# Two decoder blocks: attention and retention, state-space mixer, feed-forward, state caches

A Trainium2 kernel in raw Bass, and a series of changes to it. Each change is traced through the code, then its result is given.

The sync engine streams weight chunks into eight `raw` slots. The scalar engine splits each chunk into a high part in three `hi` slots, the vector engine adds the low part, and the PE multiplies them against the split activations `xh` and `xl` into four PSUM banks `acc`. `split_loop` runs the splits `LOOK` = 2 chunks ahead and evacuates each panel of four output tiles, with the counts `used`, `acc_done`, `hi_done`, `lo_done` and `drained` ordering the engines. Between these phases come the attention, retention and state-space parts, which work in `acc`, `aux` and shared work buffers, and the GPSIMD queue loads and stores states by DMA. Every cross-engine order is written by hand as a semaphore wait.

## The inputs

The reference program's inputs, by name, type and shape:

~~~text
x_prompt: float32 [1, 256, 2048]
x_sample: float32 [8, 1, 2048]
cache_k: float32 [1, 20, 128, 8, 128]
cache_v: float32 [1, 20, 128, 8, 128]
page_table: int32 [8, 2]
state_ret: float32 [1, 8, 8, 128, 256]
state_ssm: float32 [1, 8, 64, 64, 128]
state_ssm_conv: float32 [1, 8, 3, 6144]
state_ffn_conv: float32 [2, 8, 2, 11264]
ln1_g: float32 [2, 2048]
ln1_b: float32 [2, 2048]
ln2_g: float32 [2, 2048]
ln2_b: float32 [2, 2048]
w_in_ab: float32 [1, 2048, 9216]
w_out_ab: float32 [1, 3072, 2048]
sb_bias: float32 [1, 8]
w_in_ssd: float32 [1, 2048, 10304]
conv_w_ssd: float32 [1, 4, 6144]
conv_b_ssd: float32 [1, 6144]
dt_bias: float32 [1, 64]
a_log: float32 [1, 64]
d_skip: float32 [1, 64]
norm_w_ssd: float32 [1, 4096]
w_out_ssd: float32 [1, 4096, 2048]
w_up: float32 [2, 2048, 11264]
conv_w_ffn: float32 [2, 3, 11264]
conv_b_ffn: float32 [2, 11264]
w_down: float32 [2, 5632, 2048]
~~~

## The kernel

This version passes the check below. Parts that the changes do not touch are left out, as marked.

~~~python
from contextlib import ExitStack
import math
import numpy as np
import concourse.bass as bass
from concourse import mybir
F32 = mybir.dt.float32
F32R = mybir.dt.float32r
I32 = mybir.dt.int32
ALU = mybir.AluOpType
ACT = mybir.ActivationFunctionType
AX = mybir.AxisListType
P = 128
D = 2048
SEQ = 256
NB = 8
T = SEQ + NB
KT = D // P
H = 8
DEPTH = 2
PAST = 256
PAGE = 128
NPG = PAST // PAGE
NPHYS = 20
FF = 11 * D // 4
FT = FF // P
SSM_IN = 2 * D
XST = SSM_IN // P
G = 8
CT = XST + 2 * G
NH = 64
HD = 64
ALPHA = float((2 * DEPTH) ** 0.25)
EPS = 1e-5
SCALE = float(128 ** -0.5)
GAMMA = [1.0 - 2.0 ** (-5.0 - h) for h in range(H)]
QA, VR, KA, VA, QR, KR = 0, 8, 24, 32, 40, 48
AB_TILES = 56
BM, CM, XS = 0, 8, 16
CK = 4
CN = 4
CW = CK * CN * P
NRAW = 8
NHI = 3
LOOK = 2
class Step:
    def __init__(self, base, reg=None):
        self.base, self.reg = base, reg
    def at(self, times, plus):
        fixed = self.base * times + plus
        return fixed if self.reg is None else self.reg * times + fixed
    def next(self):
        return Step(self.base + 1, self.reg)
class Phase:
    def __init__(self, name, iters, panels, kc, ring):
        self.name, self.iters, self.panels, self.kc, self.ring = name, iters, panels, kc, ring
        self.body = panels * kc
    def place(self, before):
        self.chunk0, self.panel0, self.acc0 = before
# ... lines 59 to 80 left out
    def previous(slots):
        last, out = {}, []
        for n, s in enumerate(slots):
            out.append(last.get(s, -1))
            last[s] = n
        return out
    return {ph.name: ph for ph in phases}, phases, c, uses, previous(raw), previous(hi)
PHASES, ORDER, CHUNKS, USES, RAW_PREV, HI_PREV = plan()
CONST = {}
def const_layout():
    at = 0
    for name, width in (("ident", P), ("ones", P), ("upper", P), ("rot", P), ("mask", 384), ("cap", 384),
                        ("cosq", T), ("sinq", T), ("cosk", T), ("sink", T), ("decay", H * 384),
                        ("tend", 2 * H), ("mask2", 384)):
        CONST[name] = (at, at + width)
        at += width
    return at
CONST_W = const_layout()
def constants():
    c = np.zeros((P, CONST_W), np.float32)
    def put(name, a):
        c[:, CONST[name][0]:CONST[name][1]] = a
# ... lines 103 to 111 left out
    key = np.concatenate([np.tile(j[:, None], (1, 256)), np.tile(j[:, None] + 128, (1, 128))], 1)
# ... lines 113 to 130 left out
PARAM = {}
# ... lines 132 to 139 left out
PARAM_W = param_layout()
OUT_SHAPES = {
    "y": (P, KT, T), "kv": (P, 2 * H, T), "retp": (P, H, 256), "rets": (NB, P, H * 256),
    "ssmp": (P, XST, P), "ssms": (NB, P, SSM_IN),
    "sconv": (P, CT, 11), "sconv_old": (P, CT, 2, NB), "fconv": (DEPTH, P, 2 * FT, 10),
    "fconv_old": (DEPTH, P, 2 * FT, NB),
}
SIGNALS = (
    "att_in", "cd_p", "cd_ready", "consts_in", "conv_base", "conv_silu", "conv_tap", "dt_a", "dt_c", "ffn_out",
    "ffn_state_in", "ffn_sum", "ffn_tile", "g_arg", "g_bc", "g_bt", "g_btc", "g_cb", "g_cbm", "g_e", "g_inv",
    "g_n", "g_out", "g_sq", "g_sqrt", "g_ss", "g_ssc", "g_st", "g_stc", "g_w", "g_x", "g_xt", "g_yd", "g_yh",
    "g_z", "gate_in", "gate_out", "kv_out", "ln_a", "ln_cen", "ln_d", "ln_mean", "ln_norm", "ln_rstd", "ln_sq",
    "ln_sqrt", "ln_sqsum", "ln_sum", "ln_var", "mask_in", "page_in0", "page_in1", "page_in2", "page_used",
    "pages_in", "rn_a", "rn_b", "rn_inv", "rn_sq", "rn_sqrt", "rn_sum", "rot_c", "rot_done", "rot_m", "rot_p",
    "rs_in0", "rs_in1", "rs_km", "rs_new", "rs_o", "rs_out0", "rs_out1", "rs_t", "rs_tc", "rs_y", "rs_yc",
    "rt_k", "rt_out", "rt_p", "rt_s", "rt_st", "rt_stc", "rt_t", "rt_v", "rt_y", "rt_yc", "sb_L", "sb_arg",
    "sb_cap", "sb_e", "sb_incl", "sb_lf", "sb_m", "sb_na", "sb_part", "sb_vs", "sb_vt", "sb_w", "sb_y",
    "sb_ycopy", "sbz", "sbz_s", "sconv_in", "sconv_out", "sm_t", "small_set", "ss_h", "ss_in0", "ss_in1",
    "ss_in2", "ss_n", "ss_o", "ss_out0", "ss_out1", "ss_out2", "ss_t", "ss_x", "ss_y", "ss_ya", "ss_yd",
    "ssd_sum", "x_back", "x_hi", "x_in", "x_lo", "x_out", "y_out", "z_in",
)
def build(nc, d):
    ctx = ExitStack()
    def sb(name, shape, dt=F32):
        return ctx.enter_context(nc.sbuf_tensor(name, shape, dt))
    def sem(name):
        return ctx.enter_context(nc.semaphore(name))
    with ctx:
        NHB = 3
        with nc.sbuf_tensor("lo", [P, NRAW, CW], F32R) as lo:
            pass
        raw = sb("raw", [P, NRAW, CW])
        with nc.sbuf_tensor("work", [P, 3 * KT * T], F32) as work:
# ... lines 173 to 188 left out
        def par_of(name):
            return par[:, PARAM[name][0]:PARAM[name][1]]
# ... lines 191 to 212 left out
        acc = [ctx.enter_context(nc.psum_tensor(f"acc{n}", [P, 512], F32)) for n in range(4)]
        aux = [ctx.enter_context(nc.psum_tensor(f"aux{n}", [P, 512], F32)) for n in range(4)]
# ... lines 215 to 240 left out
        NPB = 3
# ... lines 242 to 307 left out
        def obank(h):
            return acc[h // 2][:, (h % 2) * 256:(h % 2) * 256 + 256]
        def row_of(n, rows):
            return ident[0:rows, n:n + 1].to_broadcast([rows, P])
# ... lines 312 to 317 left out
        R = {n: sem(n) for n in SIGNALS}
        block = ctx.enter_context(nc.Block())
        def chunk_of(ph, i, j):
            return i.at(ph.body, ph.chunk0 + j)
        def load_chunk(eng, ph, i, j):
            n = ph.chunk0 + i.base * ph.body + j
            if RAW_PREV[n] >= 0:
                eng.wait_ge(used, i.at(ph.body, RAW_PREV[n] + 1 - i.base * ph.body))
            c, s = chunk_of(ph, i, j), j % NRAW
            src = d["w"][c] if isinstance(c, int) else d["w"][bass.ds(c, 1)].rearrange("a p f -> (a p) f")
            eng.dma_start(raw[:, s, :], src).then_inc(landed[s], 16)
        def fill(ph, i, j):
            n = ph.chunk0 + j
            per = USES[n + ph.body] - USES[n] if ph.iters > 1 else 0
            return i.at(16 * per, 16 * USES[n])
        def hi_wait(ph, i, j):
            if i.reg is None:
                c = chunk_of(ph, i, j)
                back = c - HI_PREV[c] if HI_PREV[c] >= 0 else None
            else:
                back = min(n - HI_PREV[n] for n in (ph.chunk0 + k * ph.body + j for k in range(ph.iters))
                           if HI_PREV[n] >= 0)
            if back is None:
                return None
            if ph.ring:
                back = min(back, 3)
            back = min(back, ph.chunk0 + i.base * ph.body + j + 1)
            return i.at(ph.body, ph.chunk0 + j + 1 - back)
        def split_hi(act, ph, i, j, src):
            act.wait_ge(landed[j % NRAW], fill(ph, i, j))
            w = hi_wait(ph, i, j)
            if w is not None:
                act.wait_ge(used, w)
            if ph.ring:
                kc, s = j % ph.kc, j % 4
                act.activation(xh[:, CK * s:CK * s + CK, :], src[:, CK * kc:CK * kc + CK, :], ACT.Copy)
            act.activation(hi[:, j % NHI, :], raw[:, j % NRAW, :], ACT.Copy).then_inc(hi_done, 1)
        def split_lo(dve, ph, i, j, src):
            dve.wait_ge(hi_done, i.at(ph.body, ph.chunk0 + j + 1))
            if ph.ring:
                kc, s = j % ph.kc, j % 4
# ... lines 359 to 362 left out
        def split_loop(eng, ph, split, src, evac, first=0, end=None):
            end = ph.iters if end is None else end
            if first == 0:
                for j in range(min(LOOK, ph.body * ph.iters)):
                    split(eng, ph, Step(0), j, src)
            def body(i, last):
                since = Step(i.base - first, i.reg)
                for j in range(ph.body):
                    n = j + LOOK
                    if n < ph.body:
                        split(eng, ph, i, n, src)
                    elif not last:
                        split(eng, ph, i.next(), n - ph.body, src)
                    if j % ph.kc == ph.kc - 1:
                        evac(eng, ph, i, j // ph.kc, since.at(ph.panels, j // ph.kc))
            stop = end - 1 if end == ph.iters else end
            if stop > first:
                with eng.Fori(0, stop - first) as r:
                    body(Step(first, r), False)
            if end == ph.iters:
                body(Step(end - 1), True)
        def wait_acc(eng, ph, i, pb, n):
            if n < 3:
                eng.wait_ge(acc_done, i.at(3 * ph.panels, ph.acc0 + 3 * pb + n + 1))
            else:
                eng.wait_ge(used, i.at(ph.body, ph.chunk0 + pb * ph.kc + ph.kc))
        def products(pe, ph):
            def body(i):
                for j in range(ph.body):
                    pb, kc = j // ph.kc, j % ph.kc
                    pe.wait_ge(lo_done, i.at(ph.body, ph.chunk0 + j + 1))
                    s, r = j % NHI, j % NRAW
                    for n in range(CN):
                        if kc == 0:
                            pe.wait_ge(drained, i.at(4 * ph.panels, 4 * (ph.panel0 + pb) + n + 1))
                        for k in range(CK):
                            a = (j % 4 if ph.ring else kc) * CK + k
                            w = slice((k * CN + n) * P, (k * CN + n + 1) * P)
                            out = acc[n][:, 0:T]
                            pe.matmul(out, hi[:, s, w], xh[:, a, :], start=kc == 0 and k == 0, stop=False)
                            pe.matmul(out, hi[:, s, w], xl[:, a, :], start=False, stop=False)
                            m = pe.matmul(out, lo[:, r, w], xh[:, a, :], start=False,
                                          stop=kc == ph.kc - 1 and k == CK - 1)
                        if n < 3 and kc == ph.kc - 1:
                            m.then_inc(acc_done, 1)
                    m.then_inc(used, 1)
            with pe.Fori(0, ph.iters) as r:
                body(Step(0, r))
        @block.sync
        def _(sp):
            sp.dma_start(x_[:, :], d["x"]).then_inc(R["x_in"], 16)
            for ph in ORDER:
                for j in range(ph.body):
                    load_chunk(sp, ph, Step(0), j)
                if ph.iters > 1:
                    with sp.Fori(0, ph.iters - 1) as r:
                        for j in range(ph.body):
                            load_chunk(sp, ph, Step(1, r), j)
        @block.gpsimd
        def _(pool):
# ... lines 423 to 446 left out
            def ret_store(b):
                pool.wait_ge(R["rs_new"], H * (b + 1))
                pool.dma_start(d["rets"][b].rearrange("p (h e) -> p h e", h=H), s0buf[b % 2])\
                    .then_inc(R[f"rs_out{b % 2}"], 16)
# ... lines 451 to 467 left out
            def ffn(layer):
                pool.wait_ge(used, PHASES[f"up{layer}"].chunk0)
                if layer == 0:
                    pool.wait_ge(R["kv_out"], 16)
                else:
                    pool.wait_ge(R["sconv_out"], 32)
                pool.dma_start(fst, d["fst"][layer]).then_inc(R["ffn_state_in"], 16)
                up = PHASES[f"up{layer}"]
                pool.wait_ge(drained, 4 * (up.panel0 + up.iters * up.panels) + 4)
                pool.wait_ge(R["ffn_state_in"], 16 * (layer + 1))
                pool.dma_start(d["fconv"][layer], fnew).then_inc(R["ffn_out"], 16)
                pool.dma_start(d["fconv_old"][layer], fst[:, :, 1, :]).then_inc(R["ffn_out"], 16)
# ... lines 480 to 497 left out
            def state_load(u):
                b, half = u // 2, u % 2
                if u >= NHB:
                    pool.wait_ge(R["ss_y"], u - NHB + 1)
                    pool.wait_ge(R[f"ss_out{u % NHB}"], 16 * (u // NHB))
                pool.dma_start(hbuf[u % NHB], d["ssm0"][b][:, half * 2048:half * 2048 + 2048])\
                    .then_inc(R[f"ss_in{u % NHB}"], 16)
# ... lines 505 to 521 left out
            pool.wait_ge(R["ss_ya"], 1)
            pool.wait_ge(R["gate_out"], 16 * 12)
            for g in range(G):
                if g >= 1:
                    pool.wait_ge(R["g_z"], g)
                pool.dma_start(zg, d["gate"][:, 4 * g:4 * g + 4, :]).then_inc(R["z_in"], 16)
                pool.wait_ge(R["g_stc"], g + 1)
                pool.dma_start(d["ssmp"][:, 4 * g:4 * g + 4, :], hst).then_inc(R["g_out"], 16)
            pool.wait_ge(R["g_n"], XST)
            pool.wait_ge(R["g_out"], 16 * G)
            pool.dma_start(x_[:, :], d["xsave"]).then_inc(R["x_back"], 16)
            ffn(1)
            pool.wait_ge(R["ln_a"], 4 * (KT // 2))
            pool.wait_ge(R["ln_d"], 4 * (KT // 2))
            pool.dma_start(d["y"], x_[:, :]).then_inc(R["y_out"], 16)
            pool.wait_ge(R["y_out"], 16)
            pool.wait_ge(R["ffn_out"], 64)
            pool.wait_ge(R["rt_out"], 16)
            pool.wait_ge(R["kv_out"], 16)
        @block.scalar
        def _(act):
            a = act.activation
            def apart(eng):
                eng.wait_ge(R["consts_in"], 32)
            def copy_tiles(eng, ph, i, pb, q):
                for n in range(CN):
                    wait_acc(eng, ph, i, pb, n)
                    apart(eng)
                    t = q * CN + n
                    dst = pt[:, t, :] if isinstance(t, int) else pt[:, bass.ds(t, 1), :].rearrange("p a n -> p (a n)")
                    a(dst, acc[n][:, 0:T], ACT.Copy).then_inc(drained, 1)
            def gate_tiles(base):
                def evac(eng, ph, i, pb, q):
                    eng.wait_ge(R["gate_out"], q * 16 + base * 16)
                    for n in range(CN):
                        wait_acc(eng, ph, i, pb, n)
                        a(stage[:, n, :], acc[n][:, 0:T], ACT.Silu).then_inc(drained, 1)
                return evac
            def conv_base(w, bias, dst, silu):
                def evac(eng, ph, i, pb, q):
                    for n in range(CN):
                        wait_acc(eng, ph, i, pb, n)
                        apart(eng)
                        ch = q * CN + n
                        col = (lambda v: v[:, ch:ch + 1] if isinstance(ch, int) else v[:, bass.ds(ch, 1)])
                        a(dst(q, n), acc[n][:, 0:T], ACT.Identity, bias=col(bias), scale=col(w))\
                            .then_inc(R["conv_base"], 1)
                    eng.wait_ge(drained, i.at(4 * ph.panels, 4 * (ph.panel0 + pb) + 8))
                    a(small[:, 2:3], small[:, 1:2], ACT.Silu)
                    silu(q)
                return evac
            act.wait_ge(R["x_in"], 16)
            a(xh[:, :, :], x, ACT.Copy).then_inc(R["x_hi"], 1)
            act.wait_ge(R["consts_in"], 32)
            act.wait_ge(R["small_set"], 2)
            ab = PHASES["ab"]
            split_loop(act, ab, split_hi, None, copy_tiles, 0, 7)
            split_loop(act, ab, split_hi, None, gate_tiles(0), 7, 9)
            act.wait_ge(R["att_in"], 16)
            def sb_z(h):
# ... lines 582 to 588 left out
                if h >= 2:
                    act.wait_ge(R["sb_y"], h - 1)
                a(vtok[h % 2][:, 0, :], bk[2][:, 0:256], ACT.Copy).then_inc(R["sb_vs"], 1)
            def sb_softplus(h, n=384):
                e = temps[h % 2][1][:, 0:n]
                act.wait_ge(R["sb_na"], h + 1)
                a(e, e, ACT.Exp).then_inc(R["sb_e"], 1)
                act.wait_ge(R["sb_e"], h + 1)
                a(e, e, ACT.Ln, bias=one_col).then_inc(R["sb_L"], 1)
            def sb_weight(h, n=384):
                e = temps[h % 2][1][:, 0:n]
                act.wait_ge(R["sb_cap"], h + 1)
                a(e, e, ACT.Exp).then_inc(R["sb_w"], 1)
            def sb_out(h):
                act.wait_ge(R["sb_y"], h + 1)
                a(pt[:, QA + h, 0:SEQ], banks[h % 2][3][:, 0:SEQ], ACT.Copy).then_inc(R["sb_ycopy"], 1)
# ... lines 605 to 649 left out
            def norm(l, split):
                act.wait_ge(R["ln_cen"], l + 1)
                a(lsq, x, ACT.Square).then_inc(R["ln_sq"], 1)
                act.wait_ge(R["ln_var"], l + 1)
                a(lrt, aux[1][:, 0:T], ACT.Sqrt, bias=eps_col, scale=1.0 / D).then_inc(R["ln_sqrt"], 1)
                act.wait_ge(R["ln_norm"], l + 1)
                for t in range(KT // 2):
                    a(x[:, t, :], x[:, t, :], ACT.Identity, bias=lnb[:, l, t:t + 1], scale=lng[:, l, t:t + 1])\
                        .then_inc(R["ln_a"], 1)
                if split:
                    act.wait_ge(R["ln_d"], (l + 1) * (KT // 2))
                    act.wait_ge(R["ln_a"], (l + 1) * (KT // 2))
                    a(xh[:, :, :], x, ACT.Copy).then_inc(R["x_hi"], 1)
            def no_evac(eng, ph, i, pb, q):
                pass
            def ffn(layer):
                up, down = PHASES[f"up{layer}"], PHASES[f"down{layer}"]
                def silu(q):
                    a(stage[:, 0:2, :], stage[:, 0:2, :], ACT.Silu).then_inc(R["conv_silu"], 1)
                base = conv_base(fcw[:, layer, 2, :], fcb[:, layer, :], lambda q, n: stage[:, n, :], silu)
                def evac(eng, ph, i, pb, q):
                    eng.wait_ge(R["ffn_tile"], q + layer * (FT // 2))
                    base(eng, ph, i, pb, q)
                act.wait_ge(R["ffn_sum"], 3 * (layer + 1))
                split_loop(act, up, split_hi, None, evac)
                act.wait_ge(R["ffn_tile"], (layer + 1) * (FT // 2))
                split_loop(act, down, split_hi, pt, no_evac)
            act.wait_ge(R["rn_b"], 1)
            act.wait_ge(R["sb_ycopy"], H + 1)
            split_loop(act, PHASES["out_ab"], split_hi, pt, no_evac)
            norm(0, True)
            ffn(0)
            norm(1, True)
            split_loop(act, PHASES["dt"], split_hi, None, no_evac)
            act.wait_ge(used, PHASES["dt"].chunk0 + 1)
            a(dtraw[:, :], acc[0][0:NH, 0:T], ACT.Identity, bias=par_of("dtb")[0:NH, :]).then_inc(drained, 4)
            def xbc_tile(q, n):
                t = q * CN + n
                return pt[:, t, :] if isinstance(t, int) else pt[:, bass.ds(t, 1), :].rearrange("p a n -> p (a n)")
            def xbc_silu(q):
                v = pt[:, q * CN:q * CN + CN, :] if isinstance(q, int) else pt[:, bass.ds(q * CN, CN), :]
                a(v, v, ACT.Silu).then_inc(R["conv_silu"], 1)
            act.wait_ge(R["ssd_sum"], 5)
            split_loop(act, PHASES["ssd"], split_hi, None, conv_base(scw[:, 3, :], scb, xbc_tile, xbc_silu), 0, 6)
            split_loop(act, PHASES["ssd"], split_hi, None, gate_tiles(4), 6, 10)
            act.wait_ge(R["dt_c"], 1)
            a(dte[0:NH, :], dte[0:NH, :], ACT.Exp).then_inc(R["dt_a"], 1)
            act.wait_ge(R["dt_a"], 1)
            a(dte[0:NH, :], dte[0:NH, :], ACT.Ln, bias=one_col[0:NH, :]).then_inc(R["dt_a"], 1)
            a(acol[0:NH, :], par_of("alog")[0:NH, :], ACT.Exp).then_inc(R["dt_a"], 1)
            act.wait_ge(R["dt_c"], 4)
            a(wendT[0:NH, :], cumT[0:NH, :], ACT.Exp, bias=cumT[0:NH, SEQ - 1:SEQ], scale=-1.0).then_inc(R["dt_a"], 1)
            a(cdT[0:NH, :], dA[0:NH, SEQ:T], ACT.Exp).then_inc(R["dt_a"], 1)
            def head_decay(n):
                act.wait_ge(R["g_arg"], n + 1)
                a(esb[n % 2], esb[n % 2], ACT.Exp).then_inc(R["g_e"], 1)
            for g in range(G):
                act.wait_ge(R["g_bt"], g + 1)
                if g == 0:
                    act.wait_ge(R["z_in"], 16)
                a(btok, aux[1][:, 0:256].rearrange("p (c s) -> p c s", c=2), ACT.Copy).then_inc(R["g_btc"], 1)
                for k in range(8):
                    head_decay(8 * g + k)
                act.wait_ge(R["g_st"], g + 1)
                if g >= 1:
                    act.wait_ge(R["g_out"], 16 * g)
                a(hst, aux[0][:, :].rearrange("p (t s) -> p t s", t=4), ACT.Copy).then_inc(R["g_stc"], 1)
                act.wait_ge(R["g_z"], g + 1)
                a(gsq, pt[:, XS + 4 * g:XS + 4 * g + 4, :], ACT.Square).then_inc(R["g_sq"], 1)
            act.wait_ge(R["g_ssc"], G)
            a(gsum, gsum, ACT.Sqrt).then_inc(R["g_sqrt"], 1)
            act.wait_ge(R["g_n"], XST)
            act.wait_ge(R["g_out"], 16 * G)
            split_loop(act, PHASES["out_ssd"], split_hi, pt[:, XS:XS + XST, :], no_evac)
            norm(2, True)
            ffn(1)
            norm(3, False)
        @block.vector
        def _(dve):
            tt, ts, stt = dve.tensor_tensor, dve.tensor_scalar, dve.scalar_tensor_tensor
            def no_evac(eng, ph, i, pb, q):
                pass
            def residual(ph_name):
                def evac(eng, ph, i, pb, q):
                    for n in range(CN):
                        wait_acc(eng, ph, i, pb, n)
                        t = q * CN + n
                        v = x[:, t, :] if isinstance(t, int) else x[:, bass.ds(t, 1), :].rearrange("p a n -> p (a n)")
                        stt(v, v, ALPHA, acc[n][:, 0:T], ALU.mult, ALU.add).then_inc(drained, 1)
                return evac
            def taps(w, sums, new, tap0, conv0, dst, width, after):
                def evac(eng, ph, i, pb, q):
                    for n in range(CN):
                        ch = q * CN + n
                        one = (lambda v: v[:, ch:ch + 1] if isinstance(ch, int) else v[:, bass.ds(ch, 1)])
                        row = (lambda v: v[:, ch, :] if isinstance(ch, int)
                               else v[:, bass.ds(ch, 1), :].rearrange("p a n -> p (a n)"))
                        eng.wait_ge(R["conv_base"], q * CN + (conv0 + n + 1))
                        y, h = dst(q, n), acc[n]
                        tap = tap0 + n * (width - 2)
                        dve.tensor_copy(row(new), h[:, T - NB - (width - 1):T])
                        tt(y[:, SEQ:T], y[:, SEQ:T], row(sums), ALU.add)
                        for k in range(1, width):
                            if k > 1:
                                eng.wait_ge(R["conv_tap"], q * (CN * (width - 2)) + (tap + k - 1))
                            ins = stt(y[:, k:SEQ], h[:, 0:SEQ - k], one(w[:, width - 1 - k, :]), y[:, k:SEQ],
                                      ALU.mult, ALU.add)
                            ins.then_inc(R["conv_tap"] if k < width - 1 else drained, 1)
                    after(eng, ph, i, pb, q)
                return evac
            dve.memset(small[:, 0:1], EPS).then_inc(R["small_set"], 1)
            dve.memset(small[:, 1:8], 1.0).then_inc(R["small_set"], 1)
            for n in range(4):
                dve.memset(acc[n][:, :], 0.0).then_inc(drained, 1)
            dve.wait_ge(R["x_hi"], 1)
            tt(xl[:, :, :], x, xh[:, :, :].bitcast(F32), ALU.subtract).then_inc(R["x_lo"], 1)
            split_loop(dve, PHASES["ab"], split_lo, None, no_evac)
            dve.wait_ge(R["att_in"], 16)
            dve.wait_ge(drained, 4 * PHASES["out_ab"].panel0 + 4)
            for m in range(2 * H):
                tile = pt[:, QR + m, :]
                cos, sin = (trig[:, 0, :], trig[:, 1, :]) if m < H else (trig[:, 2, :], trig[:, 3, :])
                t = temps[m % 2][0][:, 0:T]
                dve.wait_ge(R["rot_p"], m + 1)
                tt(t, sin, aux[m % 4][:, 0:T], ALU.mult).then_inc(R["rot_m"], 1)
                tt(tile, tile, cos, ALU.mult).then_inc(R["rot_c"], 1)
                dve.wait_ge(R["rot_m"], m + 1)
                dve.wait_ge(R["rot_c"], m + 1)
                tt(tile, tile, t, ALU.add).then_inc(R["rot_done"], 1)
            dve.wait_ge(R["rot_done"], 2 * H)
            def sb_neg(h, n=384):
                zs, e, _ = temps[h % 2]
                dve.wait_ge(R["sbz_s"], h + 1)
                if h >= 2:
                    dve.wait_ge(R["sb_y"], h - 1)
                stt(e[:, 0:n], zs[:, 0:n], -1.0, zs[:, 0:n], ALU.mult, ALU.min).then_inc(R["sb_na"], 1)
            def sb_fail(h, n=384):
                zs, e, lf = (v[:, 0:n] for v in temps[h % 2])
                dve.wait_ge(R["sb_L"], h + 1)
                stt(lf, zs, 0.0, e, ALU.max, ALU.add).then_inc(R["sb_lf"], 1)
                if h < H:
                    dve.wait_ge(R["sb_lf"], h + 1)
                    tt(lf, lf, mask, ALU.mult).then_inc(R["sb_m"], 1)
# ... lines 793 to 835 left out
            def key_of(b):
                if b >= 1:
                    dve.wait_ge(R["rs_o"], 4 * b)
                ts(ktm[0:NB, :], kts[0:NB, :], ident[0:NB, b:b + 1], None, ALU.mult).then_inc(R["rs_km"], 1)
# ... lines 840 to 861 left out
            def norm(l, split):
                dve.wait_ge(drained, ln_after[l])
                by_token = (lambda v: v.rearrange("p t n -> p n t"))
                dve.tensor_reduce(lsum, by_token(x), AX.X, ALU.add).then_inc(R["ln_sum"], 1)
                dve.wait_ge(R["ln_mean"], l + 1)
                stt(x, aux[0][:, 0:T].unsqueeze(1).to_broadcast([P, KT, T]), -1.0 / D, x, ALU.mult, ALU.add)\
                    .then_inc(R["ln_cen"], 1)
                dve.wait_ge(R["ln_sq"], l + 1)
                dve.tensor_reduce(lsum, by_token(lsq), AX.X, ALU.add).then_inc(R["ln_sqsum"], 1)
                dve.wait_ge(R["ln_sqrt"], l + 1)
                dve.reciprocal(lrt, lrt).then_inc(R["ln_rstd"], 1)
                dve.wait_ge(R["ln_rstd"], l + 1)
                tt(x, x, lrt.unsqueeze(1).to_broadcast([P, KT, T]), ALU.mult).then_inc(R["ln_norm"], 1)
                dve.wait_ge(R["ln_norm"], l + 1)
                for t in range(KT // 2, KT):
                    ts(x[:, t, :], x[:, t, :], lng[:, l, t:t + 1], lnb[:, l, t:t + 1], ALU.mult, ALU.add)\
                        .then_inc(R["ln_d"], 1)
                if split:
                    n = {0: 2, 1: 3, 2: 4}[l]
                    dve.wait_ge(R["x_hi"], n)
                    tt(xl[:, :, :], x, xh[:, :, :].bitcast(F32), ALU.subtract).then_inc(R["x_lo"], 1)
            def ffn(layer):
                up, down = PHASES[f"up{layer}"], PHASES[f"down{layer}"]
                dve.wait_ge(R["ffn_state_in"], 16 * (layer + 1))
                for k, o in ((0, fsum), (1, ftmp)):
                    w = fcw[:, layer, k, :].unsqueeze(2).to_broadcast([P, 2 * FT, NB])
                    tt(o, fst[:, :, k, :], w, ALU.mult).then_inc(R["ffn_sum"], 1)
                dve.wait_ge(R["ffn_sum"], 3 * layer + 2)
                tt(fsum, fsum, ftmp, ALU.add).then_inc(R["ffn_sum"], 1)
                dve.wait_ge(R["ffn_sum"], 3 * layer + 3)
                def product(eng, ph, i, pb, q):
                    eng.wait_ge(R["conv_silu"], q + (conv_silu0[layer] + 1))
                    v = pt[:, 2 * q:2 * q + 2, :] if isinstance(q, int) else pt[:, bass.ds(q * 2, 2), :]
                    tt(v, stage[:, 0:2, :], stage[:, 2:4, :], ALU.mult).then_inc(R["ffn_tile"], 1)
                ev = taps(fcw[:, layer], fsum, fnew, tap0[layer], 4 * conv_silu0[layer],
                          lambda q, n: stage[:, n, :], 3, product)
                split_loop(dve, up, split_lo, None, ev)
                dve.wait_ge(R["ffn_tile"], (layer + 1) * (FT // 2))
                split_loop(dve, down, split_lo, pt, residual("down"))
            dve.wait_ge(R["rn_b"], 1)
            dve.wait_ge(R["x_back"], 16)
            split_loop(dve, PHASES["out_ab"], split_lo, pt, residual("out"))
            norm(0, True)
            ffn(0)
            norm(1, True)
            split_loop(dve, PHASES["dt"], split_lo, None, no_evac)
            dve.wait_ge(R["sconv_in"], 16)
            wb = (lambda k: scw[:, k, :].unsqueeze(2).to_broadcast([P, CT, NB]))
            tt(ssum, sst[:, :, 0, :], wb(0), ALU.mult).then_inc(R["ssd_sum"], 1)
            for k in (1, 2):
                tt(stmp, sst[:, :, k, :], wb(k), ALU.mult).then_inc(R["ssd_sum"], 1)
                dve.wait_ge(R["ssd_sum"], 2 * k)
                tt(ssum, ssum, stmp, ALU.add).then_inc(R["ssd_sum"], 1)
                dve.wait_ge(R["ssd_sum"], 2 * k + 1)
            def xbc_tile(q, n):
                t = q * CN + n
                return pt[:, t, :] if isinstance(t, int) else pt[:, bass.ds(t, 1), :].rearrange("p a n -> p (a n)")
# ... lines 919 to 922 left out
            split_loop(dve, ssd, split_lo, None, no_evac, 6, 10)
            dve.wait_ge(used, PHASES["out_ssd"].chunk0)
            dve.wait_ge(R["x_out"], 16)
            dve.wait_ge(drained, 4 * PHASES["out_ssd"].panel0 + 4)
# ... lines 927 to 963 left out
            dve.wait_ge(R["ss_yd"], 1)
            tt(xs_s, xs_s, aux[3][:, 0:XST * NB].rearrange("p (t b) -> p t b", b=NB), ALU.add).then_inc(R["ss_ya"], 1)
            dskip, normw = par_of("dskip"), par_of("normw")
            dve.wait_ge(R["mask_in"], 16)
            dve.wait_ge(R["z_in"], 16)
            def pair_out(n):
                dve.wait_ge(R["g_yh"], 2 * n + 2)
                v = pt[:, XS + n, 0:SEQ]
                stt(v, v, dskip[:, n:n + 1], aux[2 + n % 2][:, 0:SEQ], ALU.mult, ALU.add).then_inc(R["g_yd"], 1)
            def exponent(n):
                dve.wait_ge(R["g_bc"], n // 2 + 1)
                if n >= 2:
                    dve.wait_ge(R["g_w"], n - 1)
                bk, o, e = acc[2 + (n // 2) % 2], (n % 2) * 256, esb[n % 2]
                ts(e[:, 0:256], bk[:, o:o + 256], nctok[:, 0, n:n + 1], 0.0, ALU.add, ALU.min)
                ts(e[:, 256:384], bk[:, o + 128:o + 256], nctok[:, 1, n:n + 1], 0.0, ALU.add, ALU.min)\
                    .then_inc(R["g_arg"], 1)
            for g in range(G):
                dve.wait_ge(R["g_cb"], g + 1)
                tt(cbm, smask, aux[0][:, 0:384], ALU.mult).then_inc(R["g_cbm"], 1)
                for c in range(2):
                    dve.wait_ge(R["g_xt"], 2 * g + c + 1)
                    src = acc[c][:, :].rearrange("p (h e) -> p h e", e=HD)
                    for o, f in ((xdt, dtok), (xw, wend)):
                        ins = tt(o[:, c, :].rearrange("p (h e) -> p h e", e=HD),
                                 f[:, c, 8 * g:8 * g + 8].unsqueeze(2).to_broadcast([P, 8, HD]), src, ALU.mult)
                ins.then_inc(R["g_x"], 1)
                dve.wait_ge(R["g_cbm"], g + 1)
                exponent(8 * g)
                for k in range(8):
                    n = 8 * g + k
                    if k < 7:
                        exponent(n + 1)
                    dve.wait_ge(R["g_e"], n + 1)
                    if n >= 2:
                        dve.wait_ge(R["g_yh"], n - 1)
                    tt(wsb[n % 2], esb[n % 2], cbm, ALU.mult).then_inc(R["g_w"], 1)
                    if k % 2 == 1 and k >= 3:
                        pair_out(n // 2 - 1)
                pair_out(4 * g + 3)
                dve.wait_ge(R["z_in"], 16 * (g + 1))
                dve.wait_ge(R["g_yd"], 4 * g + 4)
                v = pt[:, XS + 4 * g:XS + 4 * g + 4, :]
                tt(v, v, zg, ALU.mult).then_inc(R["g_z"], 1)
                dve.wait_ge(R["g_ss"], g + 1)
                ts(gsum[:, g, :], aux[1][:, 0:T], 1.0 / 512, EPS, ALU.mult, ALU.add).then_inc(R["g_ssc"], 1)
            dve.wait_ge(R["g_sqrt"], 1)
            dve.reciprocal(gsum, gsum).then_inc(R["g_inv"], 1)
            dve.wait_ge(R["g_inv"], 1)
            for t in range(XST):
                v = pt[:, XS + t, :]
                stt(v, v, normw[:, t:t + 1], gsum[:, t // 4, :], ALU.mult, ALU.mult).then_inc(R["g_n"], 1)
            dve.wait_ge(R["g_n"], XST)
            dve.wait_ge(R["x_back"], 32)
            split_loop(dve, PHASES["out_ssd"], split_lo, pt[:, XS:XS + XST, :], residual("out"))
# ... lines 1019 to 1022 left out
        def _(pe):
            mm = pe.matmul
            def turn(out, src):
                k = src.shape[0]
                return pe.transpose(out, src, ident[0:k, 0:k])
# ... lines 1028 to 1046 left out
            def sb_sum(h):
                bk, lf = banks[h % 2], temps[h % 2][2]
                pe.wait_ge(R["sb_m"], h + 1)
                if h >= 2:
                    pe.wait_ge(R["sb_arg"], h - 1)
                mm(bk[1][:, 0:384], upper, lf, start=True, stop=False)
                mm(bk[1][:, P:SEQ], ones, lf[:, 256:384], start=False, stop=True).then_inc(R["sb_incl"], 1)
# ... lines 1054 to 1069 left out
            def page_at(n):
                pe.wait_ge(R[f"page_in{n % NPB}"], 16 * (n // NPB + 1))
                return page[n % NPB]
# ... lines 1073 to 1166 left out
            def norm(l):
                pe.wait_ge(R["ln_sum"], l + 1)
                mm(aux[0][:, 0:T], ones, lsum, start=True, stop=True).then_inc(R["ln_mean"], 1)
                pe.wait_ge(R["ln_sqsum"], l + 1)
                mm(aux[1][:, 0:T], ones, lsum, start=True, stop=True).then_inc(R["ln_var"], 1)
# ... lines 1172 to 1206 left out
            def spread(n):
                b, g = n // G, n % G
                if n >= 4:
                    pe.wait_ge(R["ss_n"], n - 3)
                mm(acc[g % 4][:, :], row_of(b, NB), xds[0:NB, g * 512:g * 512 + 512], start=True, stop=True)\
                    .then_inc(R["ss_o"], 1)
# ... lines 1213 to 1229 left out
            for g in range(G):
                bm, cm = pt[:, BM + g, :], pt[:, CM + g, :]
                if g >= 1:
                    pe.wait_ge(R["g_stc"], g)
                mm(aux[0][:, 0:256], bm[:, 0:P], cm[:, 0:SEQ], start=True, stop=True)
                mm(aux[0][:, 256:384], bm[:, P:SEQ], cm[:, P:SEQ], start=True, stop=True).then_inc(R["g_cb"], 1)
                if g >= 1:
                    pe.wait_ge(R["g_ssc"], g)
                for c in range(2):
                    m = turn(aux[1][:, c * P:c * P + P], bm[:, c * P:c * P + P])
                m.then_inc(R["g_bt"], 1)
                for c in range(2):
                    for t in range(4):
                        m = turn(acc[c][:, t * P:t * P + P], pt[:, XS + 4 * g + t, c * P:c * P + P])
                    m.then_inc(R["g_xt"], 1)
                def decays(q):
                    n = 4 * g + q
                    if n >= 2:
                        pe.wait_ge(R["g_arg"], 2 * (n - 1))
                    for k in range(2):
                        m = mm(acc[2 + n % 2][:, k * 256:k * 256 + 256], row_of(2 * n + k, NH), cumT[0:NH, :],
                               start=True, stop=True)
                    m.then_inc(R["g_bc"], 1)
                decays(0)
                for q in range(4):
                    if q < 3:
                        decays(q + 1)
                    n = 4 * g + q
                    if n >= 2:
                        pe.wait_ge(R["g_yd"], n - 1)
                    if q == 0:
                        pe.wait_ge(R["g_x"], g + 1)
                    for k in range(2):
                        h = 2 * n + k
                        pe.wait_ge(R["g_w"], h + 1)
                        o = (2 * q + k) * HD
                        y = aux[2 + n % 2][k * HD:k * HD + HD, :]
                        mm(y[:, 0:SEQ], xdt[:, 0, o:o + HD], wsb[h % 2][:, 0:SEQ], start=True, stop=False)
                        m = mm(y[:, P:SEQ], xdt[:, 1, o:o + HD], wsb[h % 2][:, 256:384], start=False, stop=True)
                        m.then_inc(R["g_yh"], 1)
                pe.wait_ge(R["g_btc"], g + 1)
                for t in range(4):
                    o = slice(t * P, t * P + P)
                    mm(aux[0][:, o], xw[:, 0, o], btok[:, 0, :], start=True, stop=False)
                    m = mm(aux[0][:, o], xw[:, 1, o], btok[:, 1, :], start=False, stop=True)
                m.then_inc(R["g_st"], 1)
                pe.wait_ge(R["g_sq"], g + 1)
                for t in range(4):
                    m = mm(aux[1][:, 0:T], ones, gsq[:, t, :], start=t == 0, stop=t == 3)
                m.then_inc(R["g_ss"], 1)
            products(pe, PHASES["out_ssd"])
            norm(2)
            pe.wait_ge(R["x_lo"], 4)
            products(pe, PHASES["up1"])
            products(pe, PHASES["down1"])
            norm(3)
_INPUTS = {}
def feature_major(a, axis=-1):
    a = np.moveaxis(np.asarray(a), axis, 0)
    return np.ascontiguousarray(np.moveaxis(a.reshape((-1, P) + a.shape[1:]), 1, 0))
def chunks(w, panels_of, kc):
    k, n = w.shape
    v = w.reshape(k // (CK * P), CK, P, n // (CN * P), CN * P)
    return v.transpose(3, 0, 2, 1, 4).reshape(-1, P, CW)
def kernel(**inputs):
    import concourse.bacc as bacc
# ... lines 1296 to 1309 left out
    def by_pairs(a):
        v = a.reshape(a.shape[:-1] + (2 * FT, P))
        return v[..., pairs, :].reshape(a.shape)
# ... lines 1313 to 1320 left out
    def put(name, a, rows=P):
        param[0:rows, PARAM[name][0]:PARAM[name][1]] = a.reshape(rows, -1)
# ... lines 1323 to 1329 left out
    def bcx(a):
        return np.concatenate([a[..., SSM_IN:], a[..., :SSM_IN]], -1)
# ... lines 1332 to 1347 left out
    }
    arrays = {k: np.ascontiguousarray(v) for k, v in arrays.items()}
    nc = bacc.Bacc("TRN2", target_bir_lowering=False, num_devices=1)
    d = {k: nc.dram_tensor(f"in_{k}", v.shape, mybir.dt.from_np(v.dtype), kind="ExternalInput").ap()
         for k, v in arrays.items()}
    for k, shape in OUT_SHAPES.items():
        d[k] = nc.dram_tensor(f"out_{k}", shape, F32, kind="ExternalOutput").ap()
    d["gate"] = nc.dram_tensor("gate", (P, XST, T), F32, kind="Internal").ap()
    d["xsave"] = nc.dram_tensor("xsave", (P, KT * T), F32, kind="Internal").ap()
    d["x"] = d["x"]
    d["y"] = d["y"].rearrange("p t n -> p (t n)")
    build(nc, d)
    r = run_bass_kernel_spmd(nc, [{f"in_{k}": v for k, v in arrays.items()}], core_ids=[0]).results[0]
    o = {k: r[f"out_{k}"].reshape(s) for k, s in OUT_SHAPES.items()}
    def tokens(a):
        return a.transpose(2, 1, 0).reshape(a.shape[2], -1)
    y = tokens(o["y"])
    k, v = tokens(o["kv"][:, 0:H]), tokens(o["kv"][:, H:])
    back = np.argsort(pairs)
    def channels(a, undo):
        return np.moveaxis(a[:, undo], (1, 0), (-2, -1)).reshape(a.shape[2:] + (-1,))
# ... lines 1369 to 1387 left out
~~~

## The check

Each version is built for the chip and then run in the instruction-level simulator with its race detector on. The run must end, and the outputs must be finite and agree with the reference within bounds. A version can fail by a data race (a PSUM bank conflict among them), a semaphore race, a deadlock, NaN or inf, wrong values, a read of memory that it has not written, or a refusal by the build. The simulator fills memory that was never written with NaN and refuses most reads of bytes that still belong to an earlier tile.

## Change 1, to the kernel above

~~~diff
--- before.py
+++ after.py
@@ -341,7 +341,8 @@
                 return None
             if ph.ring:
                 back = min(back, 3)
-            back = min(back, ph.chunk0 + i.base * ph.body + j + 1)
+            if i.reg is not None:
+                back = min(back, ph.chunk0 + i.base * ph.body + j)
             return i.at(ph.body, ph.chunk0 + j + 1 - back)
         def split_hi(act, ph, i, j, src):
             act.wait_ge(landed[j % NRAW], fill(ph, i, j))
@@ -376,9 +377,11 @@
                     if j % ph.kc == ph.kc - 1:
                         evac(eng, ph, i, j // ph.kc, since.at(ph.panels, j // ph.kc))
             stop = end - 1 if end == ph.iters else end
-            if stop > first:
+            if stop - first > 1:
                 with eng.Fori(0, stop - first) as r:
                     body(Step(first, r), False)
+            elif stop > first:
+                body(Step(first), False)
             if end == ph.iters:
                 body(Step(end - 1), True)
         def wait_acc(eng, ph, i, pb, n):
@@ -552,7 +555,8 @@
                     a(dst, acc[n][:, 0:T], ACT.Copy).then_inc(drained, 1)
             def gate_tiles(base):
                 def evac(eng, ph, i, pb, q):
-                    eng.wait_ge(R["gate_out"], q * 16 + base * 16)
+                    if base or q:
+                        eng.wait_ge(R["gate_out"], q * 16 + base * 16)
                     for n in range(CN):
                         wait_acc(eng, ph, i, pb, n)
                         a(stage[:, n, :], acc[n][:, 0:T], ACT.Silu).then_inc(drained, 1)
@@ -668,11 +672,11 @@
                     a(stage[:, 0:2, :], stage[:, 0:2, :], ACT.Silu).then_inc(R["conv_silu"], 1)
                 base = conv_base(fcw[:, layer, 2, :], fcb[:, layer, :], lambda q, n: stage[:, n, :], silu)
                 def evac(eng, ph, i, pb, q):
-                    eng.wait_ge(R["ffn_tile"], q + layer * (FT // 2))
+                    eng.wait_ge(R["ffn_tile"], q + (layer * (FT // 2) + 1))
                     base(eng, ph, i, pb, q)
                 act.wait_ge(R["ffn_sum"], 3 * (layer + 1))
                 split_loop(act, up, split_hi, None, evac)
-                act.wait_ge(R["ffn_tile"], (layer + 1) * (FT // 2))
+                act.wait_ge(R["ffn_tile"], (layer + 1) * (FT // 2) + 1)
                 split_loop(act, down, split_hi, pt, no_evac)
             act.wait_ge(R["rn_b"], 1)
             act.wait_ge(R["sb_ycopy"], H + 1)
@@ -896,7 +900,7 @@
                 ev = taps(fcw[:, layer], fsum, fnew, tap0[layer], 4 * conv_silu0[layer],
                           lambda q, n: stage[:, n, :], 3, product)
                 split_loop(dve, up, split_lo, None, ev)
-                dve.wait_ge(R["ffn_tile"], (layer + 1) * (FT // 2))
+                dve.wait_ge(R["ffn_tile"], (layer + 1) * (FT // 2) + 1)
                 split_loop(dve, down, split_lo, pt, residual("down"))
             dve.wait_ge(R["rn_b"], 1)
             dve.wait_ge(R["x_back"], 16)
@@ -1283,7 +1287,6 @@
             products(pe, PHASES["up1"])
             products(pe, PHASES["down1"])
             norm(3)
-_INPUTS = {}
 def feature_major(a, axis=-1):
     a = np.moveaxis(np.asarray(a), axis, 0)
     return np.ascontiguousarray(np.moveaxis(a.reshape((-1, P) + a.shape[1:]), 1, 0))
@@ -1354,7 +1357,6 @@
         d[k] = nc.dram_tensor(f"out_{k}", shape, F32, kind="ExternalOutput").ap()
     d["gate"] = nc.dram_tensor("gate", (P, XST, T), F32, kind="Internal").ap()
     d["xsave"] = nc.dram_tensor("xsave", (P, KT * T), F32, kind="Internal").ap()
-    d["x"] = d["x"]
     d["y"] = d["y"].rearrange("p t n -> p (t n)")
     build(nc, d)
     r = run_bass_kernel_spmd(nc, [{f"in_{k}": v for k, v in arrays.items()}], core_ids=[0]).results[0]
~~~

The change raises the `ffn_tile` thresholds in both `ffn` functions by one, limits the clamp in `hi_wait` to register steps, emits single-pass loops without `Fori`, skips a zero `gate_out` wait and drops two unused lines. Two things are to be checked: whether `ffn_tile` receives enough increments to meet every raised threshold, and whether `hi_wait` still returns a count that protects the reused `hi` slot.

`FT // 2` is 22, so each layer's up phase has 22 panels, and `product` raises `ffn_tile` by one per panel. At layer 0 and q = 0 the scalar engine waits in `evac` for `q + (layer * (FT // 2) + 1)`, which is 1, before it calls `base`. Product 0 runs on the vector engine after `taps`, which waits on `conv_base`, and after `conv_silu`. Both counts are raised inside `base`, behind the scalar engine's wait.

So the scalar engine holds at `ffn_tile` = 0, needing product 0. The vector engine holds at `conv_base`, needing the scalar engine. No tap of panel 0 raises `drained`, so the PE holds at panel 1's `drained` wait. `used` then stops, and the sync engine can reuse no more `raw` slots. The circle is closed at the first panel.

In `hi_wait`, a static `back` is `c - HI_PREV[c]`, at most c, so the removed clamp to c + 1 never acted. The register clamp only lowers `back`, which raises the wait. The slots stay protected; the circle alone stops the kernel.

Verdict: it deadlocks.

Result: the version deadlocked.

~~~text
DeadlockException: Deadlock detected!
simulate(): machine quiescent with 29 timeline(s) still parked — deadlock:
  core 0 I-13420: parked on SemWait { wait: SyncWait { sync_type: semaphore, id: 110, ant_name: Some("used"), wait_mode: sem_ge_reg, wait_value: None, wait_reg: Some("SP_tmp_266") }, receive_overhead_ns: 0 }
  core 0 I-13553: parked on SemWait { wait: SyncWait { sync_type: semaphore, id: 125, ant_name: Some("ffn_tile"), wait_mode: sem_ge_reg, wait_value: None, wait_reg: Some("Activation_tmp_2256") }, receive_overhead_ns: 4 }
  core 0 I-13610: parked on SemWait { wait: SyncWait { sync_type: semaphore, id: 117, ant_name: Some("conv_base"), wait_mode: sem_ge_reg, wait_value: None, wait_reg: Some("DVE_tmp_4427") }, receive_overhead_ns: 11 }
[cut]
~~~

## Change 2, to the kernel above

~~~diff
--- before.py
+++ after.py
@@ -997,7 +997,7 @@
                     dve.wait_ge(R["g_e"], n + 1)
                     if n >= 2:
                         dve.wait_ge(R["g_yh"], n - 1)
-                    tt(wsb[n % 2], esb[n % 2], cbm, ALU.mult).then_inc(R["g_w"], 1)
+                    stt(wsb[n % 2], esb[n % 2], 1.0, cbm, ALU.min, ALU.mult).then_inc(R["g_w"], 1)
                     if k % 2 == 1 and k >= 3:
                         pair_out(n // 2 - 1)
                 pair_out(4 * g + 3)
@@ -1245,7 +1245,7 @@
                 def decays(q):
                     n = 4 * g + q
                     if n >= 2:
-                        pe.wait_ge(R["g_arg"], 2 * (n - 1))
+                        pe.wait_ge(R["g_e"], 2 * (n - 1))
                     for k in range(2):
                         m = mm(acc[2 + n % 2][:, k * 256:k * 256 + 256], row_of(2 * n + k, NH), cumT[0:NH, :],
                                start=True, stop=True)
~~~

The change clamps `esb` to at most 1.0 while multiplying it by `cbm` into `wsb`, and makes `decays` wait on `g_e` instead of `g_arg`. Two things are to be checked: whether `g_e` at `2 * (n - 1)` is always reachable and implies that the reads of the reused `acc` bank are over, and whether the clamp leaves every wanted weight in `wsb` unchanged.

`decays(q)` with n = 4g + q refills `acc[2 + n % 2]`, last filled for n − 2, whose heads are 2n − 4 and 2n − 3. `exponent` reads that bank and raises `g_arg`; `head_decay` waits for `g_arg` at head + 1 and raises `g_e` once per head. `g_e` at 2(n − 1) therefore includes head 2n − 3, whose bank reads ended before its `Exp` began.

For q = 2 or 3 the PE has already issued pair n − 2, which waited for `g_w` at 2n − 2. For q = 0 or 1 in a later group it has passed `g_w` at 8g, which is no less. The vector engine raises `g_w` for head h only after `g_e` at h + 1. The new threshold already stands when the PE reaches it, so no circle can form.

`exponent` ends with `ALU.min` against 0.0, so each exponent is at most 0 and its exponential at most 1. `min(esb, 1.0)` can only trim a table error just above 1; every other weight goes unchanged into the product with `cbm`, and `g_w` still rises once per head.

Verdict: it passes the check.

Result: the version passed the check.

## Change 3, to the kernel above

~~~diff
--- before.py
+++ after.py
@@ -757,8 +757,9 @@
                             ins.then_inc(R["conv_tap"] if k < width - 1 else drained, 1)
                     after(eng, ph, i, pb, q)
                 return evac
+            dve.memset(small[:, 7:8], 1.0).then_inc(R["ffn_tile"], 1)
             dve.memset(small[:, 0:1], EPS).then_inc(R["small_set"], 1)
-            dve.memset(small[:, 1:8], 1.0).then_inc(R["small_set"], 1)
+            dve.memset(small[:, 1:7], 1.0).then_inc(R["small_set"], 1)
             for n in range(4):
                 dve.memset(acc[n][:, :], 0.0).then_inc(drained, 1)
             dve.wait_ge(R["x_hi"], 1)
~~~

The change sets column 7 of `small` in a separate memset that increments `ffn_tile`, and leaves columns 1 to 6 to the `small_set` memset. Two things are to be checked: whether every reader of column 7 of `small` is ordered after its memset, and whether `stage` and `pt` stay protected when each `ffn_tile` wait is met one product earlier.

The three memsets cover columns 7, 0 and 1 to 6, so all eight are still written. Column 7 is issued first, and `small_set` reaches 2 only with the third memset. The VectorE queue is strict FIFO (the Trainium skill, PSUM page), and the scalar engine passes `act.wait_ge(R["small_set"], 2)` before its first phase, ahead of any read of `small` on that queue.

With one count in hand, `evac`'s wait for panel q is met after product q − 2, while product q − 1 can still be reading `stage`. The scalar engine overwrites `stage` only after `wait_acc`, which needs the PE's fourth chunk of panel q. The PE waits on `lo_done` for it, and with `LOOK` = 2 the vector engine splits that chunk after panel q − 1's `evac`, hence after product q − 1.

The wait before the down phase is met after 21 of 22 products, leaving `pt` tiles 42 and 43. Chunk 10 reads them. Its ring wait needs `used` at `chunk0` + 8, so the PE has finished down chunk 7, which the vector engine split after the last product.

Verdict: it passes the check.

Result: the version passed the check.

## Change 4, on top of change 3

~~~diff
--- before.py
+++ after.py
@@ -341,7 +341,8 @@
                 return None
             if ph.ring:
                 back = min(back, 3)
-            back = min(back, ph.chunk0 + i.base * ph.body + j + 1)
+            if i.reg is not None:
+                back = min(back, ph.chunk0 + i.base * ph.body + j)
             return i.at(ph.body, ph.chunk0 + j + 1 - back)
         def split_hi(act, ph, i, j, src):
             act.wait_ge(landed[j % NRAW], fill(ph, i, j))
@@ -376,9 +377,11 @@
                     if j % ph.kc == ph.kc - 1:
                         evac(eng, ph, i, j // ph.kc, since.at(ph.panels, j // ph.kc))
             stop = end - 1 if end == ph.iters else end
-            if stop > first:
+            if stop - first > 1:
                 with eng.Fori(0, stop - first) as r:
                     body(Step(first, r), False)
+            elif stop > first:
+                body(Step(first), False)
             if end == ph.iters:
                 body(Step(end - 1), True)
         def wait_acc(eng, ph, i, pb, n):
@@ -552,7 +555,8 @@
                     a(dst, acc[n][:, 0:T], ACT.Copy).then_inc(drained, 1)
             def gate_tiles(base):
                 def evac(eng, ph, i, pb, q):
-                    eng.wait_ge(R["gate_out"], q * 16 + base * 16)
+                    if base or q:
+                        eng.wait_ge(R["gate_out"], q * 16 + base * 16)
                     for n in range(CN):
                         wait_acc(eng, ph, i, pb, n)
                         a(stage[:, n, :], acc[n][:, 0:T], ACT.Silu).then_inc(drained, 1)
@@ -668,11 +672,11 @@
                     a(stage[:, 0:2, :], stage[:, 0:2, :], ACT.Silu).then_inc(R["conv_silu"], 1)
                 base = conv_base(fcw[:, layer, 2, :], fcb[:, layer, :], lambda q, n: stage[:, n, :], silu)
                 def evac(eng, ph, i, pb, q):
-                    eng.wait_ge(R["ffn_tile"], q + layer * (FT // 2))
+                    eng.wait_ge(R["ffn_tile"], q + (layer * (FT // 2) + 1))
                     base(eng, ph, i, pb, q)
                 act.wait_ge(R["ffn_sum"], 3 * (layer + 1))
                 split_loop(act, up, split_hi, None, evac)
-                act.wait_ge(R["ffn_tile"], (layer + 1) * (FT // 2))
+                act.wait_ge(R["ffn_tile"], (layer + 1) * (FT // 2) + 1)
                 split_loop(act, down, split_hi, pt, no_evac)
             act.wait_ge(R["rn_b"], 1)
             act.wait_ge(R["sb_ycopy"], H + 1)
@@ -897,7 +901,7 @@
                 ev = taps(fcw[:, layer], fsum, fnew, tap0[layer], 4 * conv_silu0[layer],
                           lambda q, n: stage[:, n, :], 3, product)
                 split_loop(dve, up, split_lo, None, ev)
-                dve.wait_ge(R["ffn_tile"], (layer + 1) * (FT // 2))
+                dve.wait_ge(R["ffn_tile"], (layer + 1) * (FT // 2) + 1)
                 split_loop(dve, down, split_lo, pt, residual("down"))
             dve.wait_ge(R["rn_b"], 1)
             dve.wait_ge(R["x_back"], 16)
@@ -1284,7 +1288,6 @@
             products(pe, PHASES["up1"])
             products(pe, PHASES["down1"])
             norm(3)
-_INPUTS = {}
 def feature_major(a, axis=-1):
     a = np.moveaxis(np.asarray(a), axis, 0)
     return np.ascontiguousarray(np.moveaxis(a.reshape((-1, P) + a.shape[1:]), 1, 0))
@@ -1355,7 +1358,6 @@
         d[k] = nc.dram_tensor(f"out_{k}", shape, F32, kind="ExternalOutput").ap()
     d["gate"] = nc.dram_tensor("gate", (P, XST, T), F32, kind="Internal").ap()
     d["xsave"] = nc.dram_tensor("xsave", (P, KT * T), F32, kind="Internal").ap()
-    d["x"] = d["x"]
     d["y"] = d["y"].rearrange("p t n -> p (t n)")
     build(nc, d)
     r = run_bass_kernel_spmd(nc, [{f"in_{k}": v for k, v in arrays.items()}], core_ids=[0]).results[0]
~~~

The change raises the `ffn_tile` thresholds by one, limits the clamp in `hi_wait` to register steps, emits single-pass loops without `Fori`, and skips the `gate_out` wait when `base` and `q` are zero. Two things are to be checked: whether the `ffn_tile` thresholds match the initial memset's increment plus the products, and whether `hi_wait` and the unrolled `split_loop` body keep every slot wait sufficient and reachable.

The vector engine's column-7 memset raises `ffn_tile` to 1, and each layer adds `FT // 2` = 22 products. `evac` asks for q + 22·layer + 1, so q = 0 of layer 0 is met by the memset, and every later panel by exactly q products of its layer. The waits before the down phase ask for 23 and 45, the memset plus all products so far.

In `hi_wait` a static `back` is `c - HI_PREV[c]`, at most c, so the old clamp to c + 1 never acted, and the wait is `HI_PREV[c]` + 1 or stricter. Under a register, `back` can only shrink, which raises the count. The loop body splits from index 2, so the clamp itself is 2 or more: where it acts, the wait asks for a chunk already split, whose earlier panel the scalar engine has passed.

A single-pass body with `Step(first)` gives the same `at` values as register 0, and `i.next()` reaches the following step as before. The `ab` gate range 7 to 9 thus has integer q from 0 to 3, and the skipped `gate_out` wait asked for 0.

Verdict: it passes the check.

Result: the version passed the check.

## Change 5, on top of change 2

~~~diff
--- before.py
+++ after.py
@@ -146,9 +146,9 @@
 }
 SIGNALS = (
     "att_in", "cd_p", "cd_ready", "consts_in", "conv_base", "conv_silu", "conv_tap", "dt_a", "dt_c", "ffn_out",
-    "ffn_state_in", "ffn_sum", "ffn_tile", "g_arg", "g_bc", "g_bt", "g_btc", "g_cb", "g_cbm", "g_e", "g_inv",
-    "g_n", "g_out", "g_sq", "g_sqrt", "g_ss", "g_ssc", "g_st", "g_stc", "g_w", "g_x", "g_xt", "g_yd", "g_yh",
-    "g_z", "gate_in", "gate_out", "kv_out", "ln_a", "ln_cen", "ln_d", "ln_mean", "ln_norm", "ln_rstd", "ln_sq",
+    "ffn_state_in", "ffn_sum", "ffn_tile", "g_bc", "g_bt", "g_btc", "g_cb", "g_cbm", "g_e", "g_inv", "g_n",
+    "g_out", "g_sq", "g_sqrt", "g_ss", "g_ssc", "g_st", "g_stc", "g_w", "g_x", "g_xt", "g_yd", "g_yh", "g_z",
+    "gate_in", "gate_out", "kv_out", "ln_a", "ln_cen", "ln_d", "ln_mean", "ln_norm", "ln_rstd", "ln_sq",
     "ln_sqrt", "ln_sqsum", "ln_sum", "ln_var", "mask_in", "page_in0", "page_in1", "page_in2", "page_used",
     "pages_in", "rn_a", "rn_b", "rn_inv", "rn_sq", "rn_sqrt", "rn_sum", "rot_c", "rot_done", "rot_m", "rot_p",
     "rs_in0", "rs_in1", "rs_km", "rs_new", "rs_o", "rs_out0", "rs_out1", "rs_t", "rs_tc", "rs_y", "rs_yc",
@@ -567,7 +567,7 @@
                         a(dst(q, n), acc[n][:, 0:T], ACT.Identity, bias=col(bias), scale=col(w))\
                             .then_inc(R["conv_base"], 1)
                     eng.wait_ge(drained, i.at(4 * ph.panels, 4 * (ph.panel0 + pb) + 8))
-                    a(small[:, 2:3], small[:, 1:2], ACT.Silu)
+                    apart(eng)
                     silu(q)
                 return evac
             act.wait_ge(R["x_in"], 16)
@@ -701,8 +701,16 @@
             a(wendT[0:NH, :], cumT[0:NH, :], ACT.Exp, bias=cumT[0:NH, SEQ - 1:SEQ], scale=-1.0).then_inc(R["dt_a"], 1)
             a(cdT[0:NH, :], dA[0:NH, SEQ:T], ACT.Exp).then_inc(R["dt_a"], 1)
             def head_decay(n):
-                act.wait_ge(R["g_arg"], n + 1)
-                a(esb[n % 2], esb[n % 2], ACT.Exp).then_inc(R["g_e"], 1)
+                h, bk = n, acc[2 + (n // 2) % 2]
+                act.wait_ge(R["g_bc"], n // 2 + 1)
+                if n >= 2:
+                    act.wait_ge(R["g_w"], n - 1)
+                else:
+                    act.wait_ge(R["z_in"], 16)
+                o = (n % 2) * 256
+                e = esb[n % 2]
+                a(e[:, 0:256], bk[:, o:o + 256], ACT.Exp, bias=nctok[:, 0, h:h + 1])
+                a(e[:, 256:384], bk[:, o + 128:o + 256], ACT.Exp, bias=nctok[:, 1, h:h + 1]).then_inc(R["g_e"], 1)
             for g in range(G):
                 act.wait_ge(R["g_bt"], g + 1)
                 if g == 0:
@@ -719,7 +727,6 @@
             act.wait_ge(R["g_ssc"], G)
             a(gsum, gsum, ACT.Sqrt).then_inc(R["g_sqrt"], 1)
             act.wait_ge(R["g_n"], XST)
-            act.wait_ge(R["g_out"], 16 * G)
             split_loop(act, PHASES["out_ssd"], split_hi, pt[:, XS:XS + XST, :], no_evac)
             norm(2, True)
             ffn(1)
@@ -989,11 +996,8 @@
                                  f[:, c, 8 * g:8 * g + 8].unsqueeze(2).to_broadcast([P, 8, HD]), src, ALU.mult)
                 ins.then_inc(R["g_x"], 1)
                 dve.wait_ge(R["g_cbm"], g + 1)
-                exponent(8 * g)
                 for k in range(8):
                     n = 8 * g + k
-                    if k < 7:
-                        exponent(n + 1)
                     dve.wait_ge(R["g_e"], n + 1)
                     if n >= 2:
                         dve.wait_ge(R["g_yh"], n - 1)
~~~

The change has `head_decay` compute `Exp` straight from `acc` with bias `nctok`, drops `g_arg` and the `exponent` calls, replaces a dummy `Silu` with `apart`, and removes a `g_out` wait. Two things are to be checked: whether `g_bc`, `g_w` and `z_in` order every access of `head_decay` to `acc`, `nctok` and `esb`, and whether the last `hst` store is ordered before any overwrite of its bytes.

In `head_decay`, `g_bc` at n // 2 + 1 follows the PE's fill of the bank, `g_w` at n − 1 follows head n − 2's read of `esb[n % 2]`, and the PE refills a bank after `g_e`, which now counts these reads. Heads 0 and 1 wait for `z_in`. The accesses are ordered, but `exponent` also held the sum to `ALU.min` with 0.0, and the activation has only a bias.

For columns before the partition's token the sum is positive: up to 127 steps of softplus dt times `Exp` of `alog`. A mean step of 0.7 gives 88.9, past 88.7, where fp32 `Exp` overflows. `a(e[:, 0:256], bk[:, o:o + 256], ...)` then writes inf, as for odd n on `acc[3]` with o = 256. `ALU.min` would cut it to 1.0 in the `wsb` product, where `cbm` masks it; the check demands finite values.

The scalar engine's last `g_out` wait is 16 · 7 = 112, and the eighth `hst` store brings 128. Its first writes of `xh` for `out_ssd` are no longer ordered after that store, which is a second fault if `hst` shares their bytes (its placement is not printed), but all 64 heads come first.

Verdict: it produces NaN or inf.

Result: the version produced NaN or inf.

~~~text
NonfiniteError: dt.float32@acc3_set+256:[[512, 128], [1, 256]]_acted has 1661 nonfinite elements, 5.0689697265625%
~~~

## Change 6, on top of change 4

~~~diff
--- before.py
+++ after.py
@@ -377,11 +377,9 @@
                     if j % ph.kc == ph.kc - 1:
                         evac(eng, ph, i, j // ph.kc, since.at(ph.panels, j // ph.kc))
             stop = end - 1 if end == ph.iters else end
-            if stop - first > 1:
+            if stop > first:
                 with eng.Fori(0, stop - first) as r:
                     body(Step(first, r), False)
-            elif stop > first:
-                body(Step(first), False)
             if end == ph.iters:
                 body(Step(end - 1), True)
         def wait_acc(eng, ph, i, pb, n):
@@ -901,7 +899,7 @@
                 ev = taps(fcw[:, layer], fsum, fnew, tap0[layer], 4 * conv_silu0[layer],
                           lambda q, n: stage[:, n, :], 3, product)
                 split_loop(dve, up, split_lo, None, ev)
-                dve.wait_ge(R["ffn_tile"], (layer + 1) * (FT // 2) + 1)
+                dve.wait_ge(R["ffn_tile"], (layer + 1) * (FT // 2))
                 split_loop(dve, down, split_lo, pt, residual("down"))
             dve.wait_ge(R["rn_b"], 1)
             dve.wait_ge(R["x_back"], 16)
~~~

The change restores `Fori` for single-pass loops in `split_loop` and lowers the vector engine's `ffn_tile` threshold before the down phase by one. Two things are to be checked: whether the last `product` write to `pt` is complete before `split_lo` reads it, and whether `gate_tiles` builds and waits correctly on `gate_out` when `q` comes from `Fori(0, 1)`.

Product 21 of a layer writes `pt` tiles 42 and 43. The vector engine's lowered wait, `(layer + 1) * (FT // 2)`, is met by the memset's count plus all products but that one. Yet `split_lo` opens with `dve.wait_ge(hi_done, i.at(ph.body, ph.chunk0 + j + 1))`, and the scalar engine raises `hi_done` for a down chunk only after its own wait for `(layer + 1) * (FT // 2) + 1`, which is 23 or 45. That count includes the last product, so no down-phase read of `pt` by `split_lo` precedes it.

The `ab` gate range has first = 7 and stop = 8, so `Fori(0, 1)` runs `body(Step(7, r), False)`. There `since` is `Step(0, r)` and q is r · 2 + pb. With r = 0 the first panel needs no wait, since it would ask for 0, and the second waits for 16, one earlier store of `stage`. The final static body asks for 32 and 48. Each panel therefore overwrites `stage` only after the stores of all panels before it.

Verdict: it passes the check.

Result: the version passed the check.
